# A change to a kernel

A Trainium2 kernel in raw Bass. Each change is traced through the code before it is run; then its result is given, and at the end why.

## The inputs

From the reference program:

~~~python
D_MODEL = 1024
BATCH = 1
SEQ = 512
DEPTH = 2
CHUNK = 64
Q_BLOCK = 128
N_HEADS = 8
QK_NOPE_DIM = 128
QK_ROPE_DIM = 64
V_HEAD_DIM = 128
Q_LORA_RANK = 512
KV_LORA_RANK = 256
ROPE_THETA = 10000.0
MAX_POS_OFFSET = 16384
CONV_WIDTH = 3
D_FF = ((8 * D_MODEL // 3 + 255) // 256) * 256
RMS_EPS = 1e-6
N_MLA_LAYERS = (DEPTH + 1) // 2
N_CONV_LAYERS = DEPTH // 2
MLA_IN_DIM = Q_LORA_RANK + KV_LORA_RANK + QK_ROPE_DIM
kernel_name = "hybrid_mla_shortconv_swiglu_trunk"
_drawn_inputs = setup_inputs
def setup_inputs(seed: int = 0) -> dict:
    key = jax.random.key(seed)
    ks = jax.random.split(key, 24)
    def w(k, shape, fan_in):
        return jax.random.normal(k, shape, jnp.float32) * (fan_in ** -0.5)
    def gain(k, shape):
        return 1.0 + 0.05 * jax.random.normal(k, shape, jnp.float32)
    x = jax.random.normal(ks[0], (BATCH, SEQ, D_MODEL), jnp.float32)
    offset = jax.random.randint(ks[1], (BATCH, 1), 0, MAX_POS_OFFSET, dtype=jnp.int32)
    positions = (offset + jnp.arange(SEQ, dtype=jnp.int32)[None, :]).astype(jnp.int32)
    L_a, L_b = N_MLA_LAYERS, N_CONV_LAYERS
    return {
        "x": x,
        "positions": positions,
        "mla_norm": gain(ks[2], (L_a, D_MODEL)),
        "mla_w_in": w(ks[3], (L_a, D_MODEL, MLA_IN_DIM), D_MODEL),
        "mla_g_cq": gain(ks[4], (L_a, Q_LORA_RANK)),
        "mla_g_ckv": gain(ks[5], (L_a, KV_LORA_RANK)),
        "mla_w_uq": w(ks[6], (L_a, Q_LORA_RANK, N_HEADS * (QK_NOPE_DIM + QK_ROPE_DIM)), Q_LORA_RANK),
        "mla_w_ukv": w(ks[7], (L_a, KV_LORA_RANK, N_HEADS * (QK_NOPE_DIM + V_HEAD_DIM)), KV_LORA_RANK),
        "mla_w_o": w(ks[8], (L_a, N_HEADS * V_HEAD_DIM, D_MODEL), N_HEADS * V_HEAD_DIM),
        "conv_norm": gain(ks[9], (L_b, D_MODEL)),
        "conv_w_in": w(ks[10], (L_b, D_MODEL, 3 * D_MODEL), D_MODEL),
        "conv_w": w(ks[11], (L_b, CONV_WIDTH, D_MODEL), CONV_WIDTH),
        "conv_w_out": w(ks[12], (L_b, D_MODEL, D_MODEL), D_MODEL),
        "ffn_norm": gain(ks[13], (DEPTH, D_MODEL)),
        "ffn_w_gate": w(ks[14], (DEPTH, D_MODEL, D_FF), D_MODEL),
        "ffn_w_up": w(ks[15], (DEPTH, D_MODEL, D_FF), D_MODEL),
        "ffn_w_down": w(ks[16], (DEPTH, D_FF, D_MODEL), D_FF),
        "final_norm": gain(ks[17], (D_MODEL,)),
    }
def setup_inputs(seed=0):
    import zlib
    import numpy as np
    out = dict(_drawn_inputs(seed))
    spreads = {}
    factors = {'mla_norm': 3.256,
     'mla_g_cq': 5.611,
     'mla_g_ckv': 3.639,
     'ffn_norm': 3.196,
     'conv_norm': 4.398}
    for name, (base, spread) in spreads.items():
        noise = np.random.default_rng([zlib.crc32(name.encode()), seed]).standard_normal(out[name].shape)
        drawn = base * np.exp(spread * noise) if base else spread * noise
        out[name] = __import__('jax').numpy.asarray(drawn.astype(out[name].dtype))
    for name, factor in factors.items():
        out[name] = (out[name] * factor).astype(out[name].dtype)
    return out
~~~

## The kernel

This version passes the check below. Parts that the changes do not touch are left out, as marked.

~~~python
from collections import Counter
from contextlib import ExitStack, contextmanager
import math
import numpy as np
import concourse.bass as bass
from concourse import mybir
F32 = mybir.dt.float32
F32R = mybir.dt.float32r
I32 = mybir.dt.int32
ALU = mybir.AluOpType
ACT = mybir.ActivationFunctionType
AX_X = mybir.AxisListType.X
ds = bass.ds
P = 128
SEQ = 512
TOK = SEQ // P
D = 1024
KD = D // P
HEADS, NOPE, ROPE, VDIM = 8, 128, 64, 128
QRANK, KVRANK = 512, 256
KQ, KKV = QRANK // P, KVRANK // P
D_FF = (8 * D // 3 + 255) // 256 * 256
KF = D_FF // P
CONV = 3
# ... lines 25 to 27 left out
SLOT = KD * 2 * P
PAIRS = HEADS // 2
DOWN_K = [range(0, 8), range(8, 16), range(16, KF)]
# ... lines 31 to 41 left out
FREQ, SIGN, HALF_PI, HEAD_MASK = N_VEC, N_VEC + 1, N_VEC + 2, N_VEC + 3
N_COLS = N_VEC + 5
# ... lines 44 to 47 left out
PT = [VV + TOK * 2 * VDIM, VV + TOK * 2 * VDIM + TOK * PT_STEP + P]
MASK_Q = PT[1] + TOK * PT_STEP + P
# ... lines 50 to 74 stand in the diff
X_PIECES = ((0, 1), (1, 2), (2, 4), (4, 6), (6, KD))
WARM_UP = 13
# ... lines 77 to 79 left out
W_O_BANKS, DOWN_BANKS, CONV_OUT_BANKS = ((4, 5), (2, 6)), ((4, 5), (6, 7)), ((0, 1), (2, 3))
GATE_BANK, UP_BANK = 4, 0
ROUND_USES = dict(b0=6, b1=3, b2=3, b3=3, b4=2, b5=2, b6=2, b7=4)
PROB = [[h * 1280 + x for x in (0, 128, 384, 768)] for h in range(2)]
def two_pi_parts():
    rest, parts = 2 * math.pi, []
# ... lines 86 to 91 left out
class Tally:
    def __init__(self):
        self.base, self.here, self.per, self.i = Counter(), Counter(), {}, None
    def add(self, name, k=1):
        self.here[name] += k
        return self.now(name)
    def now(self, name):
        n = self.base[name] + self.here[name]
        per = self.per.get(name, 0)
        return n if self.i is None or not per else self.i * per + n
    @contextmanager
    def loop(self, engine, rounds, **per):
        self.base, self.here = self.base + self.here, Counter()
        with engine.Fori(0, rounds) as i:
            self.per, self.i = per, i
            yield i
            assert dict(+self.here) == per, (dict(self.here), per)
        self.base += Counter({k: v * rounds for k, v in per.items()})
        self.here, self.per, self.i = Counter(), {}, None
# ... lines 111 to 116 left out
def build(nc, x, head_in, positions, weights_in, out):
    with ExitStack() as ctx:
        def sb(name, cols, dt=F32):
            return ctx.enter_context(nc.sbuf_tensor(name, [P, cols], dt))
        def sem(name):
            return ctx.enter_context(nc.semaphore(name))
        head = sb("head", -(-(N_COLS + KD * SEQ) // 16) * 16)
        vec, xT = head[:, 0:N_COLS], head[:, N_COLS:N_COLS + KD * SEQ]
        arena_at = nc.sbuf_base
        sb("arena", ARENA // 4)
        assert arena_at % 64 == 0 and nc.sbuf_base == arena_at + ARENA
# ... lines 128 to 134 stand in the diff
        inner, inner_lo = placed("inner", INNER_AT, KF * SEQ, F32), placed("inner_lo", INNER_AT, KF * SEQ)
        inner_hi = placed("inner_hi", INNER_HI_AT, KF * SEQ)
# ... lines 137 to 148 stand in the diff
        acc = sb("acc", SEQ)
        ident, ones = sb("ident", P), sb("ones", P)
        row_max, exp_bias, row_sum, row_inv = (placed(n, SOFTMAX_AT + 32 * i, 8, F32)
                                               for i, n in enumerate(("row_max", "exp_bias", "row_sum", "row_inv")))
        numbers = sb("numbers", 9 * TOK + 2)
        (token_rms, token_sum, x_scale, x_scale2, latent_sum, latent_rms, latent_scale, query_sum, query_scale) = (
            numbers[:, k * TOK:(k + 1) * TOK] for k in range(9))
# ... lines 156 to 162 stand in the diff
        x_tokens = [work[:, j % 3 * D:(j % 3 + 1) * D] for j in range(TOK)]
        query_squares = [acc[:, :], sq[:, :], work[:, 3 * SEQ:4 * SEQ], work[:, 4 * SEQ:5 * SEQ]]
# ... lines 165 to 175 left out
        def gain(name, m):
            return vec[:, ds(m + VEC[name], 1)] if not isinstance(m, int) else vec[:, VEC[name] + m:VEC[name] + m + 1]
# ... lines 178 to 196 left out
        drained = [sem(f"drained{b}") for b in range(8)]
        operand_ready = sem("operand_ready")
        hi_taken = sem("hi_taken")
        squared = sem("squared")
# ... lines 201 to 211 left out
        silu_done = sem("silu_done")
# ... lines 213 to 229 left out
        formed = [sem(f"formed{s}") for s in range(2)]
        sums_hi = [sem(f"sums_hi{s}") for s in range(2)]
# ... lines 232 to 238 stand in the diff
        block = ctx.enter_context(nc.Block())
        @block.sync
        def _(sp):
            T = Tally()
            def load_x(i):
                cols = slice(N_COLS + X_PIECES[i][0] * SEQ if i else 0, N_COLS + X_PIECES[i][1] * SEQ)
                sp.dma_start(head[:, cols], head_in[:, cols]).then_inc(x_loaded[i], 16)
# ... lines 246 to 249 left out
            def loads(c0, rounds, sizes):
                per = len(sizes)
# ... lines 252 to 293 left out
        def _(pool):
# ... lines 295 to 297 left out
            def do(instruction):
                instruction.then_inc(own, 1)
                n[0] += 1
                pool.wait_ge(own, n[0])
# ... lines 302 to 320 left out
            def split(s, n=SLOT):
                pool.wait_ge(hi_split[s], T.add(f"slot{s}") - 1)
                pool.tensor_tensor(w_lo[s][:, 0:n], raw[s][:, 0:n], w_hi[s][:, 0:n], ALU.subtract).then_inc(w_split[s], 1)
# ... lines 324 to 334 left out
        def _(pe):
            T = Tally()
            def open_bank(b):
                wait(pe, drained[b], T.add(f"b{b}") - 1)
            def taken(b):
                pe.wait_ge(drained[b], T.now(f"b{b}"))
            def product(o, lhs, rhs, start, stop):
                pe.matmul(o, lhs[0], rhs[0], start=start, stop=False, skip_group_check=True)
                pe.matmul(o, lhs[0], rhs[1], start=False, stop=False, skip_group_check=True)
                return pe.matmul(o, lhs[1], rhs[0], start=False, stop=stop, skip_group_check=True)
# ... lines 345 to 350 stand in the diff
                if first:
                    for b in banks:
                        open_bank(b)
# ... lines 354 to 360 stand in the diff
                                     first and n == 0, last and n == len(ks) - 1)
                return mm
            def stat(b, tiles):
                if tiles:
                    pe.wait_ge(squares_added, T.add("added", tiles))
                open_bank(b)
                pe.matmul(bank[b][:, :], ones[:, :], acc[:, :], start=True, stop=True).then_inc(stat_summed, 1)
# ... lines 368 to 407 left out
            made = KD
# ... lines 409 to 519 left out
            early, half = range(HEADS - 2), (HEADS - 2) // 2
# ... lines 521 to 542 left out
            def winograd(s, b0):
# ... lines 544 to 554 left out
                block_product(p, blocks, 1, X_B11, True).then_inc(product_done[1], 1)
                pe.wait_ge(sums_split[s], T.add(f"sums{s}"))
                block_product(q, block_sums, 0, X_T1, True).then_inc(product_done[5], 1)
                block_product(r, blocks, 2, X_B21, True).then_inc(product_done[2], 1)
                pe.wait_ge(product_copied, T.add("copied"))
                block_product(p, block_sums, 1, X_T2, False).then_inc(product_done[6], 1)
                pe.wait_ge(product_copied, T.add("copied"))
                block_product(q, block_sums, 2, X_B22, False).then_inc(product_done[3], 1)
                block_product(t, blocks, 3, X_T4, True)
# ... lines 564 to 577 stand in the diff
                with T.loop(pe, 2, slot0=3, slot1=3, b4=1, b5=1, b6=1, b7=1):
                    for c in range(6):
                        banks, ks = DOWN_BANKS[c // 3], DOWN_K[c % 3]
                        if c % 3 < 2:
                            chunk(c % 2, banks, INNER, ks, c % 3 == 0, False, ready=made if c < 3 else None)
                        else:
                            pe.wait_ge(w_split[c % 2], T.add(f"slot{c % 2}"))
                            for m, b in enumerate(banks):
                                for n, k in enumerate(ks):
                                    if c < 3 and m == 0:
                                        pe.wait_ge(operand_ready, made + k + 1)
# ... lines 589 to 591 left out
            made = ffn(made)
            for c in range(12):
                chunk(c % 2, [2 * (c % 3), 2 * (c % 3) + 1], A, ready=made if c == 0 else None)
                if c == 0:
                    stat(6, KD)
            made += KD
            with T.loop(pe, 2, slot0=1, slot1=1, b0=1, b1=1, b2=1, b3=1):
                for s in range(2):
                    chunk(s, CONV_OUT_BANKS[s], CONV_IN, ready=made)
            made += KD
            made = ffn(made)
            for j in range(TOK):
                open_bank(j)
            for m in range(KD // 2, KD):
                pe.wait_ge(weighted, m + 1)
# ... lines 607 to 611 left out
            pe.wait_ge(squares_added, T.add("added", KD))
# ... lines 613 to 619 left out
        def _(act):
            T = Tally()
            def split(s, n=SLOT):
                k = T.add(f"slot{s}")
                act.wait_ge(raw_loaded[s], (k - 1) * 16)
                act.wait_ge(chunk_done[s], k - 1)
                act.activation(w_hi[s][:, 0:n], raw[s][:, 0:n], ACT.Copy).then_inc(hi_split[s], 1)
# ... lines 627 to 629 left out
            def token_rms_of(b, width):
                act.wait_ge(stat_summed, T.add("stat"))
                act.activation(token_rms[:, :], bank[b][:, 0:TOK], ACT.Sqrt, bias=eps[:, 0:1], scale=1.0 / width).then_inc(drained[b], 1)
            def take(dst, src, scale=1.0):
                act.activation(dst, src, ACT.Copy, scale=scale).then_inc(hi_taken, 1)
            def square(src, dst, ring):
                if ring:
                    wait(act, squares_added, max(0, T.add("added") - ring))
                act.activation(dst, src, ACT.Square).then_inc(squared, 1)
# ... lines 639 to 647 stand in the diff
                        if m == m0:
                            act.wait_ge(x_loaded[i], 16)
                    take(tile(a_hi, m), tile(xT, m), gain("mla_norm", m))
            def first_split(i):
                act.wait_ge(piece_loaded[i], 16)
                act.activation(piece(w_hi, i), piece(raw, i), ACT.Copy).then_inc(piece_hi, 1)
# ... lines 654 to 707 left out
            for h in range(2):
                act.activation(tile(a_lo, KQ + KKV + h), tile(work, 2), ACT.Copy,
                               scale=vec[:, HEAD_MASK + h:HEAD_MASK + h + 1]).then_inc(key_ready, 1)
# ... lines 711 to 729 left out
            def exps(h):
                for qi in range(TOK):
                    act.wait_ge(max_ready, T.add("max"))
                    k, L = h * TOK + qi, (qi + 1) * P
                    act.activation(work[:, PROB[h][qi]:PROB[h][qi] + L], bank[qi][:, 0:L], ACT.Exp, bias=exp_bias[:, k:k + 1],
                                   scale=query_scale[:, qi:qi + 1], accum_out=row_sum[:, k:k + 1]).then_inc(drained[qi], 1)
# ... lines 736 to 774 left out
            split(1)
            exps(1)
            normalised(1)
# ... lines 778 to 798 stand in the diff
                act.wait_ge(chunk_done[s], k - 1)
                act.activation(block_hi[s][:, :], raw[s][:, :], ACT.Copy).then_inc(hi_split[s], 1)
            def sums_hi_of(s):
                act.activation(s_hi[s][:, :], sums, ACT.Copy).then_inc(sums_hi[s], 1)
            def copy(g, n):
                b = (GATE_BANK, UP_BANK)[g] + (n == 5)
                act.wait_ge(product_done[n], T.add(f"p{n}"))
                act.activation(copies[g][(1, 5, 6).index(n)], bank[b][:, 0:HT], ACT.Copy).then_inc(product_copied, 1)
            def copy_last(g):
                b = (GATE_BANK, UP_BANK)[g]
                act.wait_ge(drained[b + 2], T.add(f"b{b + 2}"))
                act.wait_ge(chunk_done[g], T.now(f"slot{g}"))
                act.activation(copies[g][0], bank[b][:, 0:HT], ACT.Copy).then_inc(drained[b], 1)
# ... lines 812 to 828 stand in the diff
                blocks_hi(0)
# ... lines 830 to 879 stand in the diff
                    for b in range(2):
                        act.wait_ge(drained[4 + b], T.add(f"b{4 + b}"))
                        act.activation(tile(work, 2 + b), tile(work, 4 + b), ACT.Copy,
                                       scale=tap(CONV - 1, c // 3 * 2 + b)).then_inc(taps_started, 1)
                split(c % 2)
# ... lines 885 to 891 stand in the diff
            for j in range(TOK):
                act.wait_ge(tokens_turned, j + 1)
                act.activation(y_half(j, 1), bank[j][:, :], ACT.Copy, scale=query_scale[:, j:j + 1]).then_inc(right_ready, 1)
        @block.vector
        def _(v):
            T = Tally()
            def do(instruction):
                instruction.then_inc(step, 1)
                T.add("step")
            def settle():
                v.wait_ge(step, T.now("step"))
            def drain(b, instruction):
                instruction.then_inc(drained[b], 1)
                T.add(f"b{b}")
            def ready(instruction):
                instruction.then_inc(operand_ready, 1)
                T.add("operand")
            def all_ready():
                v.wait_ge(operand_ready, T.now("operand"))
            def landed(*banks):
                for b in banks:
                    v.wait_ge(drained[b], T.now(f"b{b}"))
            def done(s):
                v.wait_ge(chunk_done[s], T.now(f"slot{s}"))
            def split(s, n=SLOT):
                v.wait_ge(hi_split[s], T.add(f"slot{s}") - 1)
                v.tensor_tensor(w_lo[s][:, 0:n], raw[s][:, 0:n], w_hi[s][:, 0:n], ALU.subtract).then_inc(w_split[s], 1)
# ... lines 919 to 930 stand in the diff
                do(v.memset(acc[:, :], 0.0))
                settle()
            def add_squares(buffers):
                for buf in buffers:
                    wait(v, squares_added, T.now("added"))
                    v.wait_ge(squared, T.add("squared"))
                    T.add("added")
                    v.tensor_tensor(acc[:, :], acc[:, :], buf, ALU.add).then_inc(squares_added, 1)
            def inverse_rms(b):
                v.wait_ge(rms_done, T.add("rms"))
                drain(b, v.reciprocal(rstd[:, :], bank[b][:, :]))
                landed(b)
            def scaled(m, b):
# ... lines 944 to 1050 left out
            def rotary_queries():
                taken()
                taken()
                rest = sq[:, :]
# ... lines 1055 to 1130 left out
            turned(0, range(TOK))
            turned(1, range(TOK))
# ... lines 1133 to 1152 stand in the diff
                a21, a11, a12, a22 = blocks
                v.wait_ge(raw_loaded[s], T.now(f"slot{s}") * 16)
                wait(v, sums_split[1 - s], T.now(f"sums{1 - s}"))
                do(v.tensor_tensor(s1, a21, a22, ALU.add))
                settle()
                do(v.tensor_tensor(s2, s1, a11, ALU.subtract))
                do(v.tensor_tensor(a21, a11, a21, ALU.subtract))
                settle()
                v.tensor_tensor(s4, a12, s2, ALU.subtract).then_inc(formed[s], 1)
            def forms_split(s):
                v.wait_ge(hi_split[s], T.add(f"slot{s}") - 1)
# ... lines 1164 to 1223 stand in the diff
                b = (GATE_BANK, UP_BANK)[g] + 2
                drain(b, v.tensor_tensor(dst(0, 0), bank[b][:, 0:HT], copies[g][0], ALU.add))
            def top_right(g, dst):
                v.wait_ge(product_copied, T.add("copied", 2))
                v.wait_ge(product_done[3], T.add("p3"))
                b = (GATE_BANK, UP_BANK)[g] + 1
                drain(b, v.tensor_tensor(dst(0, 1), bank[b][:, 0:HT], copies[g][2], ALU.add))
# ... lines 1231 to 1236 left out
            def inner_product(f, m, banks):
                landed(*banks)
                v.wait_ge(silu_done, T.add("silu"))
                t = at(inner, f + m)
                v.tensor_tensor(t, t, tile(work, 3 + m), ALU.mult).then_inc(inner_ready, 1)
                T.add("inner")
            def winograd_round(f, last=False):
                def up_half(m, half):
                    return inner[:, ds(f * SEQ + (m * SEQ + half * HT), HT)]
                forms_split(1)
                top_left(0, gate_half)
# ... lines 1248 to 1254 stand in the diff
                    forms_split(0)
                top_left(1, up_half)
                if last:
                    inner_rests(range(2))
                else:
                    forms(1)
# ... lines 1261 to 1267 stand in the diff
                for b in range(2):
                    do(v.tensor_copy(at(u_hi, f + b), tile(work, w + b)))
                settle()
                for b in range(2):
                    ready(lo(at(u_lo, f + b), tile(work, w + b), at(u_hi, f + b)))
            def inner_rests(ms):
# ... lines 1274 to 1288 stand in the diff
                    for m in ms:
                        v.tensor_scalar(final_x(m), tile(xT, m), gain("final_norm", m), None, ALU.mult).then_inc(weighted, 1)
                def down_round(m, last):
                    for c in range(6):
                        if c % 3 == 2:
# ... lines 1294 to 1312 stand in the diff
                            v.wait_ge(w_split[c % 2], T.now(f"slot{c % 2}"))
                        if last and c == 2:
                            weigh(range(KD // 2))
# ... lines 1316 to 1338 stand in the diff
                done(c % 2)
                if c == 0:
                    inverse_rms(6)
# ... lines 1342 to 1364 left out
                for b in range(2):
                    do(v.tensor_tensor(B[b], B[b], y[b], ALU.mult))
# ... lines 1367 to 1374 stand in the diff
            for j in range(TOK):
                v.wait_ge(tokens_turned, TOK + j + 1)
                v.tensor_scalar(y_half(j, 0), bank[TOK + j][:, :], query_scale[:, j:j + 1], None, ALU.mult).then_inc(left_ready, 1)
def columns(w, cols):
    return w.reshape(-1, P, w.shape[1])[:, :, cols].transpose(1, 0, 2).reshape(P, -1)
def block_order(chunk):
    a = chunk.reshape(P, K_PAIRS, 2, 2, P)
    return np.concatenate([a[:, :, k, m].reshape(P, -1) for k, m in ((0, 1), (0, 0), (1, 0), (1, 1))], axis=1)
def weight_stream(w):
# ... lines 1384 to 1391 left out
    def pair(weight, h, parts):
# ... lines 1393 to 1399 left out
    for layer in range(2):
        if layer == 1:
# ... lines 1402 to 1404 left out
            for m in range(KD // 2):
                yield columns(w["conv_w_out"][0], span(m * 2 * P))
# ... lines 1407 to 1413 stand in the diff
def kernel(**inputs):
    import concourse.bacc as bacc
# ... lines 1416 to 1419 left out
    for c, chunk in enumerate(chunks):
# ... lines 1421 to 1438 left out
    result = run_bass_kernel_spmd(nc, [arrays], core_ids=[0])
    return result.results[0]["out"][None]
~~~

## The check

Each version is built for the chip and then run in the instruction-level simulator with its race detector on. The run must end, and the outputs must be finite and agree with the reference within bounds. A version can fail by a data race, a semaphore race, a deadlock, NaN or inf, wrong values, a read of memory that it has not written, or a refusal by the build. The simulator fills memory that was never written with NaN and refuses most reads of bytes that still belong to an earlier tile. The race detector takes semaphore waits and drains, with what follows from them, as order. Queue order serves between TensorE's matmuls and transposes, except in the row-tile case below; on another engine it does not order a compute instruction's write after an earlier compute instruction's read, whatever the distance. It also counts as data races, when nothing orders them, two engines on one PSUM bank and 32-partition quadrant, reads included; two matmuls from different row tiles of one tiling mode into one bank and quadrant; and two Pool instructions in which different Q7 cores both read or both write the same 16 partitions, the cores being counted from each operand's start partition. A wait on an engine's compute instruction covers its earlier compute instructions. Most reads of SBUF or PSUM bytes last written under another tensor's name are refused, padding included.

## Change 1, to the kernel above

~~~diff
--- before.py
+++ after.py
@@ -50,25 +50,24 @@
 MASK_K = MASK_Q + P
 MID_TILES = (MASK_K + P) // SEQ
 CKV = (HEADS - KKV) * SEQ
-PLAIN_ROUNDS = 3
 K_PAIRS = KD // 2
 HT = SEQ // 2
 BLOCK = K_PAIRS * P
-X_B11, X_B21, X_B22, X_T1, X_T2, X_T3, X_T4, X_FORMS = range(8)
+X_B11, X_B12, X_B21, X_B22, X_T1, X_T2, X_T3, X_T4, X_FORMS = range(9)
 X_PAIR = X_FORMS * HT
 TILE_BYTES = SEQ * 4
 PHASE = 256
-SUMS_AT = [32, 6 * TILE_BYTES + 32]
-FORMS_AT = 12 * TILE_BYTES + 64
-INNER_AT = 40 * TILE_BYTES + PHASE
-BLOCK_OFF = 32 // 4
-INNER_HI_AT = 0
-FFN_IN_AT = INNER_AT + 2 * PLAIN_ROUNDS * TILE_BYTES
-MIXER_IN_AT = KF * TILE_BYTES
-CONV_AT = HEAD_OUT_AT = (0, KD * TILE_BYTES)
-SIN_AT, SQ_AT, SOFTMAX_AT = 16 * TILE_BYTES, 17 * TILE_BYTES, 18 * TILE_BYTES
-MID_AT = [(38 + i * MID_TILES) * TILE_BYTES for i in range(2)]
-ARENA = (38 + 2 * MID_TILES) * TILE_BYTES
+PLACE = 32
+SUMS_AT = [0, 6 * TILE_BYTES]
+FORMS_AT = 12 * TILE_BYTES + PLACE
+INNER_AT = FORMS_AT + 2 * K_PAIRS * X_PAIR * 4
+INNER_HI_AT = PLACE
+HELD = 5
+MIXER_IN_AT = 2 * MID_TILES * TILE_BYTES + PLACE
+MID_AT = [i * MID_TILES * TILE_BYTES + PLACE for i in range(2)]
+CONV_AT = HEAD_OUT_AT = (INNER_AT, INNER_AT + KD * TILE_BYTES)
+SIN_AT, SQ_AT, SOFTMAX_AT = (INNER_AT + (2 * KD + i) * TILE_BYTES for i in range(3))
+ARENA = INNER_AT + KF * TILE_BYTES
 PI_BELOW = 3.1415925
 ROUND = 1.5 * 2.0 ** 23
 FIRST_PIECES = ((0, 0, 256), (0, 256, 512), (0, 512, 1024), (0, 1024, 2048), (1, 0, KR_N))
@@ -128,7 +127,6 @@
         def placed(name, at, cols, dt=F32R):
             return nc.alloc_sbuf_tensor_at(name, [P, cols], dt, offset=arena_at + at)
         a_hi, a_lo = (placed(n, MIXER_IN_AT + i * KD * TILE_BYTES, KD * SEQ) for i, n in enumerate(("a_hi", "a_lo")))
-        f_hi, f_lo = (placed(n, FFN_IN_AT + i * KD * TILE_BYTES, KD * SEQ) for i, n in enumerate(("f_hi", "f_lo")))
         mid_hi, mid_lo = (placed(n, at, MID_TILES * SEQ) for n, at in zip(("mid_hi", "mid_lo"), MID_AT))
         oo_hi, oo_lo = (placed(n, at, HEADS * SEQ) for n, at in zip(("oo_hi", "oo_lo"), HEAD_OUT_AT))
         u_hi, u_lo = (placed(n, at, KD * SEQ) for n, at in zip(("u_hi", "u_lo"), CONV_AT))
@@ -137,12 +135,12 @@
         x_hi, x_lo = (placed(n, FORMS_AT + i * K_PAIRS * X_PAIR * 4, K_PAIRS * X_PAIR) for i, n in enumerate(("x_hi", "x_lo")))
         s_hi, s_lo = ([placed(f"{n}{s}", SUMS_AT[s] + i * 3 * BLOCK * 4, 3 * BLOCK) for s in range(2)]
                       for i, n in enumerate(("s_hi", "s_lo")))
-        x_form = [placed(f"x_form{i}", SUMS_AT[i], X_PAIR + HT, F32) for i in range(2)]
+        x_form = [placed(f"x_form{i}", SUMS_AT[i], X_PAIR, F32) for i in range(2)]
         sin, sq = placed("sin", SIN_AT, SEQ, F32), placed("sq", SQ_AT, SEQ, F32)
         raw = [sb(f"raw{s}", SLOT) for s in range(2)]
-        split_slots = [sb(f"split{s}", 2 * SLOT + (PHASE // 4, 2 * BLOCK_OFF)[s], F32R) for s in range(2)]
-        w_hi, w_lo = ([t[:, i * SLOT:(i + 1) * SLOT] for t in split_slots] for i in range(2))
-        block_hi, block_lo = ([t[:, BLOCK_OFF + i * SLOT:BLOCK_OFF + (i + 1) * SLOT] for t in split_slots] for i in range(2))
+        split_slots = [sb(f"split{s}", 2 * SLOT + (PHASE, PLACE)[s] // 4, F32R) for s in range(2)]
+        block_hi, block_lo = ([t[:, i * SLOT:(i + 1) * SLOT] for t in split_slots] for i in range(2))
+        w_hi, w_lo = ([t[:, PLACE // 4 + i * SLOT:PLACE // 4 + (i + 1) * SLOT] for t in split_slots] for i in range(2))
         work = sb("work", 6 * SEQ)
         cos = sb("cos", SEQ)
         rstd = sb("rstd", SEQ)
@@ -156,7 +154,7 @@
         eps, act_scratch = numbers[:, 9 * TOK:9 * TOK + 1], numbers[:, 9 * TOK + 1:9 * TOK + 2]
         bank = [ctx.enter_context(nc.psum_tensor(f"bank{b}", [P, SEQ], F32)) for b in range(8)]
         A, MID, HEAD_OUT = (a_hi, a_lo), (mid_hi, mid_lo), (oo_hi, oo_lo)
-        FFN_IN, CONV_IN, INNER, X = (f_hi, f_lo), (u_hi, u_lo), (inner_hi, inner_lo), (x_hi, x_lo)
+        CONV_IN, INNER, X = (u_hi, u_lo), (inner_hi, inner_lo), (x_hi, x_lo)
         LATENT = tuple(t[:, CKV:CKV + KKV * SEQ] for t in HEAD_OUT)
         def tile(t, m, n=SEQ):
             return t[:, m * SEQ:m * SEQ + n]
@@ -232,7 +230,8 @@
         sums_split = [sem(f"sums_split{s}") for s in range(2)]
         product_done = {n: sem(f"product{n}_done") for n in (1, 2, 3, 5, 6)}
         product_copied = sem("product_copied")
-        x_formed, x_hi_made, x_split = sem("x_formed"), sem("x_hi_made"), sem("x_split")
+        x_scaled, x_formed, x_hi_made, x_split = sem("x_scaled"), sem("x_formed"), sem("x_hi_made"), sem("x_split")
+        gate_scaled, result_added = sem("gate_scaled"), sem("result_added")
         inner_ready = sem("inner_ready")
         step = sem("step")
         own = sem("own")
@@ -345,6 +344,9 @@
             def slot(s, c0):
                 return w_hi[s][:, c0:c0 + P], w_lo[s][:, c0:c0 + P]
             def operand(buf, k):
+                if buf is X:
+                    c = k // 2 * X_PAIR + k % 2 * SEQ
+                    return x_hi[:, c:c + SEQ], x_lo[:, c:c + SEQ]
                 return tile(buf[0], k), tile(buf[1], k)
             def chunk(s, banks, buf, ks=range(KD), first=True, last=True, ready=None, n0=0):
                 pe.wait_ge(w_split[s], T.add(f"slot{s}"))
@@ -354,7 +356,9 @@
                 k_tiles(s, banks, buf, ks, first, last, ready, n0).then_inc(chunk_done[s], 1)
             def k_tiles(s, banks, buf, ks, first, last, ready=None, n0=0):
                 for n, k in enumerate(ks):
-                    if ready is not None:
+                    if ready is not None and buf is X:
+                        pe.wait_ge(x_split, ready + k // 2 * 2 + 1)
+                    elif ready is not None:
                         pe.wait_ge(operand_ready, ready + k + 1)
                     for m, b in enumerate(banks):
                         mm = product(bank[b][:, :], slot(s, ((n0 + n) * len(banks) + m) * P), operand(buf, k),
@@ -564,14 +568,11 @@
                 pe.wait_ge(product_copied, T.add("copied"))
                 block_product(p, blocks, 0, X_T3, False).then_inc(chunk_done[s], 1)
             def ffn(made):
-                for f in range(PLAIN_ROUNDS):
-                    chunk(0, [0, 1], FFN_IN, ready=None if f else made)
-                    if f == 0:
-                        stat(4, KD)
-                    chunk(1, [2, 3], FFN_IN)
-                made += KD
-                pe.wait_ge(x_split, T.add("x", K_PAIRS))
-                with T.loop(pe, KF // 2 - PLAIN_ROUNDS, slot0=1, slot1=1, sums0=1, sums1=1, copied=6,
+                chunk(0, [0, 1], X, ready=T.now("x"))
+                stat(4, KD)
+                chunk(1, [2, 3], X)
+                pe.wait_ge(x_split, T.add("x", 2 * K_PAIRS))
+                with T.loop(pe, KF // 2 - 1, slot0=1, slot1=1, sums0=1, sums1=1, copied=6,
                             b0=1, b1=1, b2=1, b3=1, b4=1, b5=1, b6=1, b7=1):
                     winograd(0, GATE_BANK)
                     winograd(1, UP_BANK)
@@ -639,9 +640,6 @@
             def banks_used(uses):
                 for b, n in uses.items():
                     T.add(b, n)
-            def square_drained(b, src, dst, ring):
-                act.wait_ge(drained[b], T.add(f"b{b}"))
-                square(src, dst, ring)
             def take_x(ms):
                 for m in ms:
                     for i, (m0, _) in enumerate(X_PIECES):
@@ -778,21 +776,45 @@
             turned(0, range(TOK))
             turned(1, range(TOK))
             banks_used(dict(b0=6, b1=2, b2=2, b3=3, b6=1, b7=4))
-            def residuals(banks, per, sizes, last=False):
+            def residuals(banks, per, sizes, last=False, norm=None):
                 chunks = KD // 2 * per
                 for c in range(chunks):
-                    pair = c // per
+                    pair, s = c // per, c % 2
+                    if norm:
+                        x_operands(pair, banks[pair % len(banks)], norm, lambda: split(s, sizes[0]))
+                        continue
                     if not last or c < chunks - 2:
-                        split(c % 2, sizes[c % len(sizes)])
+                        split(s, sizes[c % len(sizes)])
                     if c % per == per - 1:
                         for h, b in enumerate(banks[pair % len(banks)]):
-                            square_drained(b, tile(xT, 2 * pair + h), tile(work, 4 + h), 2)
-            def silu(m, b):
-                act.wait_ge(drained[b], T.add(f"b{b}"))
+                            act.wait_ge(result_added, T.add("result"))
+                            T.add(f"b{b}")
+                            square(tile(xT, 2 * pair + h), tile(work, 4 + h), 2)
+            def x_operands(k, banks, norm, split_next):
+                buf, half = x_form[k % 2], X_PAIR // 2
+                def part_hi(n):
+                    cols = slice(k * X_PAIR + n * half, k * X_PAIR + (n + 1) * half)
+                    act.activation(x_hi[:, cols], buf[:, n * half:(n + 1) * half], ACT.Copy).then_inc(x_hi_made, 1)
+                if k == 0:
+                    split_next()
+                if k > 1:
+                    act.wait_ge(x_split, T.now("x") + 2 * (k - 1))
+                for h, b in enumerate(banks):
+                    act.wait_ge(drained[b], T.add(f"b{b}"))
+                    act.activation(tile(buf, h), tile(xT, 2 * k + h), ACT.Copy, scale=gain(norm, 2 * k + h)).then_inc(x_scaled, 1)
+                act.wait_ge(x_scaled, T.add("scaled", 2))
+                part_hi(0)
+                for h in range(2):
+                    square(tile(xT, 2 * k + h), tile(work, 4 + h), 2)
+                if k > 0:
+                    split_next()
+                act.wait_ge(x_formed, T.add("formed_x"))
+                part_hi(1)
+                if k == K_PAIRS - 1:
+                    T.add("x", 2 * K_PAIRS)
+            def silu(m):
+                act.wait_ge(gate_scaled, T.add("gated"))
                 act.activation(tile(work, 3 + m), tile(work, 3 + m), ACT.Silu).then_inc(silu_done, 1)
-            def x_hi_of(k):
-                act.wait_ge(x_formed, T.add("x"))
-                act.activation(x_hi[:, k * X_PAIR:(k + 1) * X_PAIR], x_form[k % 2][:, 0:X_PAIR], ACT.Copy).then_inc(x_hi_made, 1)
             def blocks_hi(s):
                 k = T.add(f"slot{s}")
                 act.wait_ge(formed[s], T.add(f"formed{s}"))
@@ -812,17 +834,19 @@
                 T.add(f"b{b}")
             def inner_his(ms, ready):
                 for m in ms:
-                    if m >= 2 * PLAIN_ROUNDS:
-                        act.wait_ge(inner_ready, ready + m + 1)
+                    if m > 1:
+                        act.wait_ge(inner_ready, ready + m - 1)
                     take(tile(inner_hi, m), tile(inner, m))
             def gate(copy_first=False):
                 if copy_first:
                     copy(0, 1)
+                    copy(0, 5)
                 blocks_hi(1)
                 if not copy_first:
                     copy(0, 1)
                 sums_hi_of(1)
-                copy(0, 5)
+                if not copy_first:
+                    copy(0, 5)
                 copy(0, 6)
                 copy_last(0)
             def up():
@@ -830,50 +854,42 @@
                 copy(1, 1)
                 sums_hi_of(0)
                 copy(1, 5)
-                silu(0, GATE_BANK + 1)
-                silu(1, GATE_BANK + 3)
+                silu(0)
+                silu(1)
                 copy(1, 6)
                 copy_last(1)
             def ffn(layer):
                 idle_sqrt()
                 rms(4, D)
-                for f in range(PLAIN_ROUNDS):
-                    if f < PLAIN_ROUNDS - 1:
-                        split(0)
-                    act.wait_ge(drained[1], T.add("b1"))
-                    for m in range(2):
-                        act.activation(tile(work, 3 + m), tile(work, 3 + m), ACT.Silu).then_inc(silu_done, 1)
-                    if f < PLAIN_ROUNDS - 1:
-                        x_hi_of(2 * f)
-                        split(1)
-                        x_hi_of(2 * f + 1)
-                    else:
-                        blocks_hi(0)
-                        sums_hi_of(0)
-                banks_used(dict(b0=PLAIN_ROUNDS, b2=PLAIN_ROUNDS, b3=PLAIN_ROUNDS, b4=1))
-                rest = KF // 2 - PLAIN_ROUNDS
+                blocks_hi(0)
+                sums_hi_of(0)
+                act.wait_ge(drained[1], T.add("b1"))
+                for m in range(2):
+                    act.activation(tile(work, 3 + m), tile(work, 3 + m), ACT.Silu).then_inc(silu_done, 1)
+                banks_used(dict(b0=1, b2=1, b3=1, b4=1))
+                rest = KF // 2 - 1
                 gate(copy_first=True)
                 up()
-                with T.loop(act, rest - 2, slot0=1, slot1=1, formed0=1, formed1=1, p1=2, p5=2, p6=2, b0=1, b2=1, b4=1, b5=1, b6=1, b7=1):
+                with T.loop(act, rest - 2, slot0=1, slot1=1, formed0=1, formed1=1, p1=2, p5=2, p6=2, gated=2, b0=1, b2=1, b4=1, b6=1):
                     gate()
                     up()
                 gate()
                 split(0)
                 copy(1, 1)
                 copy(1, 5)
-                silu(0, GATE_BANK + 1)
-                silu(1, GATE_BANK + 3)
-                ready = layer * (KF - 2 * PLAIN_ROUNDS) - 2 * PLAIN_ROUNDS
+                silu(0)
+                silu(1)
+                ready = layer * (KF - 2)
                 inner_his(range(2), ready)
                 copy(1, 6)
-                inner_his(range(2, 6), ready)
+                inner_his(range(2, HELD), ready)
                 copy_last(1)
-                inner_his(range(6, 12), ready)
+                inner_his(range(HELD, 12), ready)
                 split(1)
                 inner_his(range(12, KF), ready)
-                banks_used({f"b{UP_BANK + b}": rest for b in (1, 3)})
+                banks_used({f"b{b}": rest for g in (GATE_BANK, UP_BANK) for b in (g + 1, g + 3)})
                 residuals(DOWN_BANKS, 3, DOWN_AHEAD, layer == 1)
-            residuals(W_O_BANKS, 1, [SLOT])
+            residuals(W_O_BANKS, 1, [SLOT], norm="ffn_norm0")
             ffn(0)
             for c in range(12):
                 if c % 3 == 2:
@@ -885,7 +901,7 @@
                 if c == 0:
                     rms(6, D)
             banks_used(dict(b0=4, b1=4, b2=4, b3=4, b6=1))
-            residuals(CONV_OUT_BANKS, 1, [SLOT])
+            residuals(CONV_OUT_BANKS, 1, [SLOT], norm="ffn_norm1")
             ffn(1)
             token_rms_of(7, D)
             act.wait_ge(token_scaled, 1)
@@ -919,12 +935,11 @@
             def at(t, m):
                 return t[:, ds(m * SEQ, SEQ)]
             def normed(name, ms):
-                hi, rest = A if name == "conv_norm" else FFN_IN
                 for m in ms:
-                    do(v.tensor_scalar(at(hi, m), at(xT, m), gain(name, m), None, ALU.mult))
+                    do(v.tensor_scalar(at(a_hi, m), at(xT, m), gain(name, m), None, ALU.mult))
                 settle()
                 for m in ms:
-                    ready(v.scalar_tensor_tensor(at(rest, m), at(xT, m), gain(name, m), at(hi, m).bitcast(F32),
+                    ready(v.scalar_tensor_tensor(at(a_lo, m), at(xT, m), gain(name, m), at(a_hi, m).bitcast(F32),
                                                  ALU.mult, ALU.subtract))
             def clear_acc():
                 wait(v, squares_added, T.now("added"))
@@ -1133,20 +1148,48 @@
             heads((HEADS - 2) * SEQ)
             def add_result(b, m):
                 drain(b, v.tensor_tensor(at(xT, m), bank[b][:, :], at(xT, m), ALU.add))
-            def next_operands(banks, ms, name):
-                landed(*banks)
+            def add_scaled(b, m):
+                t = tile(work, b % 2)
+                drain(b, v.tensor_tensor(t, bank[b][:, :], rstd[:, :], ALU.mult))
+                landed(b)
+                v.tensor_tensor(at(xT, m), t, at(xT, m), ALU.add).then_inc(result_added, 1)
+                T.add("result")
+            def added():
+                v.wait_ge(result_added, T.now("result"))
+            def next_operands(ms, name):
+                added()
                 if name:
                     normed(name, ms)
                 add_squares([tile(work, 4), tile(work, 5)])
-            def conv_out():
-                with T.loop(v, 2, slot0=1, slot1=1, b0=1, b1=1, b2=1, b3=1, step=4, squared=4, added=4, operand=4) as i:
-                    for s in range(2):
-                        banks, ms = (2 * s, 2 * s + 1), [i * 4 + (2 * s + k) for k in range(2)]
-                        done(s)
-                        for b, m in zip(banks, ms):
-                            add_result(b, m)
-                        next_operands(banks, ms, "ffn_norm1")
-                        split(s)
+            def x_forms(k):
+                buf = x_form[k % 2]
+                b11, b12, b21, b22, t1, t2, t3, t4 = (buf[:, n * HT:(n + 1) * HT] for n in range(X_FORMS))
+                v.wait_ge(x_scaled, T.add("scaled", 2))
+                do(v.tensor_tensor(t1, b12, b11, ALU.subtract))
+                do(v.tensor_tensor(t3, b22, b12, ALU.subtract))
+                settle()
+                do(v.tensor_tensor(t2, b22, t1, ALU.subtract))
+                settle()
+                v.tensor_tensor(t4, b21, t2, ALU.subtract).then_inc(x_formed, 1)
+            def x_rest_of(k, n):
+                half = X_PAIR // 2
+                cols, own = slice(k * X_PAIR + n * half, k * X_PAIR + (n + 1) * half), slice(n * half, (n + 1) * half)
+                v.wait_ge(x_hi_made, T.add("x"))
+                v.tensor_tensor(x_lo[:, cols], x_form[k % 2][:, own], x_hi[:, cols], ALU.subtract).then_inc(x_split, 1)
+            def mixer_out(all_banks):
+                for c in range(K_PAIRS):
+                    banks = all_banks[c % 2]
+                    done(c % 2)
+                    for h, b in enumerate(banks):
+                        add_result(b, 2 * c + h)
+                    if c == 0:
+                        split(0)
+                    x_forms(c)
+                    x_rest_of(c, 0)
+                    add_squares([tile(work, 4), tile(work, 5)])
+                    if c > 0:
+                        split(c % 2)
+                    x_rest_of(c, 1)
             def forms(s):
                 blocks = [raw[s][:, k * BLOCK:(k + 1) * BLOCK] for k in range(4)]
                 s1, s2, s4 = (sums[:, k * BLOCK:(k + 1) * BLOCK] for k in range(3))
@@ -1164,60 +1207,23 @@
                 v.tensor_tensor(block_lo[s][:, :], raw[s][:, :], block_hi[s][:, :], ALU.subtract).then_inc(w_split[s], 1)
                 v.wait_ge(sums_hi[s], T.add(f"sums{s}"))
                 v.tensor_tensor(s_lo[s][:, :], sums, s_hi[s][:, :], ALU.subtract).then_inc(sums_split[s], 1)
-            def x_forms(name, k):
-                buf = x_form[k % 2]
-                def form(n):
-                    return buf[:, n * HT:(n + 1) * HT]
-                b11, b21, b22, t1, t2, t3, t4, b12 = (form(n) for n in range(X_FORMS + 1))
-                halves = buf[:, :].rearrange("p (n c) -> p n c", c=HT)[:, 0:X_FORMS + 1:X_FORMS, :]
-                if k > 1:
-                    v.wait_ge(x_split, T.now("x") - 1)
-                do(v.scalar_tensor_tensor(halves, tile(xT, 2 * k).rearrange("p (n c) -> p n c", c=HT), gain(name, 2 * k),
-                                          rstd[:, :].rearrange("p (n c) -> p n c", c=HT), ALU.mult, ALU.mult))
-                do(v.scalar_tensor_tensor(buf[:, X_B21 * HT:(X_B22 + 1) * HT], tile(xT, 2 * k + 1), gain(name, 2 * k + 1),
-                                          rstd[:, :], ALU.mult, ALU.mult))
-                settle()
-                do(v.tensor_tensor(t1, b12, b11, ALU.subtract))
-                do(v.tensor_tensor(t3, b22, b12, ALU.subtract))
-                settle()
-                do(v.tensor_tensor(t2, b22, t1, ALU.subtract))
-                settle()
-                v.tensor_tensor(t4, b21, t2, ALU.subtract).then_inc(x_formed, 1)
-            def x_forms_split(k):
-                v.wait_ge(x_hi_made, T.add("x"))
-                cols = slice(k * X_PAIR, (k + 1) * X_PAIR)
-                v.tensor_tensor(x_lo[:, cols], x_form[k % 2][:, 0:X_PAIR], x_hi[:, cols], ALU.subtract).then_inc(x_split, 1)
-            def plain_round(f, name):
+            def plain_round():
+                forms(0)
                 done(0)
-                all_ready()
-                if f == 0:
-                    inverse_rms(4)
-                landed(2, 3)
+                inverse_rms(4)
                 scaled(3, 0)
                 scaled(4, 1)
-                if f > 0:
-                    x_forms_split(2 * f - 1)
-                if f < PLAIN_ROUNDS - 1:
-                    split(0)
-                    x_forms(name, 2 * f)
-                else:
-                    forms(0)
+                forms_split(0)
+                forms(1)
+                done(1)
                 for b in range(2):
                     v.wait_ge(silu_done, T.add("silu"))
-                    do(v.tensor_tensor(tile(work, 3 + b), tile(work, 3 + b), rstd[:, :], ALU.mult))
-                settle()
-                if f == PLAIN_ROUNDS - 1:
-                    forms_split(0)
-                    forms(1)
-                done(1)
-                for b in range(2):
-                    drain(2 + b, v.tensor_tensor(tile(inner, 2 * f + b), bank[2 + b][:, :], tile(work, 3 + b), ALU.mult))
-                if f == PLAIN_ROUNDS - 1:
-                    landed(2, 3)
-                else:
-                    x_forms_split(2 * f)
-                    split(1)
-                    x_forms(name, 2 * f + 1)
+                    drain(2 + b, v.tensor_tensor(tile(inner, b), bank[2 + b][:, :], tile(work, 3 + b), ALU.mult))
+                landed(2, 3)
+            def gate_times_rms(m, banks):
+                landed(*banks)
+                t = tile(work, 3 + m)
+                v.tensor_tensor(t, t, rstd[:, :], ALU.mult).then_inc(gate_scaled, 1)
             def top_left(g, dst):
                 v.wait_ge(product_copied, T.add("copied"))
                 v.wait_ge(product_done[2], T.add("p2"))
@@ -1248,7 +1254,9 @@
                 if not last:
                     forms(0)
                 top_right(0, gate_half)
+                gate_times_rms(0, (GATE_BANK + 1, GATE_BANK + 2))
                 bottom(0, gate_half)
+                gate_times_rms(1, (GATE_BANK + 3,))
                 if last:
                     split(0)
                 else:
@@ -1261,7 +1269,7 @@
                 top_right(1, up_half)
                 inner_product(f, 0, (UP_BANK + 1, UP_BANK + 2))
                 if last:
-                    inner_rests(range(2, 6))
+                    inner_rests(range(2, HELD))
                 bottom(1, up_half)
                 inner_product(f, 1, (UP_BANK + 3,))
             def inner_operands(f, w):
@@ -1274,15 +1282,14 @@
                 for m in ms:
                     taken()
                     ready(lo(tile(inner_lo, m), tile(inner, m), tile(inner_hi, m)))
-            def ffn(norm, name):
-                for f in range(PLAIN_ROUNDS):
-                    plain_round(f, norm)
-                with T.loop(v, KF // 2 - PLAIN_ROUNDS - 1, slot0=1, slot1=1, sums0=1, sums1=1, copied=6, p2=2, p3=2, silu=2,
+            def ffn(name):
+                plain_round()
+                with T.loop(v, KF // 2 - 2, slot0=1, slot1=1, sums0=1, sums1=1, copied=6, p2=2, p3=2, silu=2,
                             inner=2, step=8, b0=1, b1=1, b2=1, b3=1, b4=1, b5=1, b6=1, b7=1) as i:
-                    winograd_round(i * 2 + 2 * PLAIN_ROUNDS)
+                    winograd_round(i * 2 + 2)
                 winograd_round(KF - 2, last=True)
                 clear_acc()
-                inner_rests(range(6, 12))
+                inner_rests(range(HELD, 12))
                 split(1)
                 inner_rests(range(12, KF))
                 def weigh(ms):
@@ -1294,19 +1301,19 @@
                             pair = c // 3
                             banks, ms = DOWN_BANKS[pair], [m + (2 * pair + k) for k in range(2)]
                             v.wait_ge(tile_summed, T.add("summed"))
-                            add_result(banks[0], ms[0])
+                            add_scaled(banks[0], ms[0])
                             if last and pair == 1:
-                                landed(banks[0])
+                                added()
                                 weigh([ms[0]])
                                 add_squares([tile(work, 4)])
                             done(c % 2)
-                            add_result(banks[1], ms[1])
+                            add_scaled(banks[1], ms[1])
                             if last and pair == 1:
-                                landed(banks[1])
+                                added()
                                 weigh([ms[1]])
                                 add_squares([tile(work, 5)])
                             else:
-                                next_operands(banks, ms, name)
+                                next_operands(ms, name)
                         if not (last and c >= 4):
                             split(c % 2, DOWN_AHEAD[c])
                         if last and c in (2, 3):
@@ -1316,23 +1323,14 @@
                         if last and c == 3:
                             weigh(range(KD // 2, KD - 2))
                 if name:
-                    with T.loop(v, 2, slot0=3, slot1=3, summed=2, b4=1, b5=1, b6=1, b7=1, step=4, squared=4, added=4, operand=4) as i:
+                    with T.loop(v, 2, slot0=3, slot1=3, summed=2, result=4, b4=1, b5=1, b6=1, b7=1, step=4, squared=4, added=4, operand=4) as i:
                         down_round(i * 4, False)
                 else:
                     down_round(0, False)
                     down_round(4, True)
             clear_acc()
-            for c in range(4):
-                banks, ms = W_O_BANKS[c % 2], (2 * c, 2 * c + 1)
-                done(c % 2)
-                for b, m in zip(banks, ms):
-                    add_result(b, m)
-                if c == 0:
-                    split(0)
-                next_operands(banks, ms, "ffn_norm0")
-                if c > 0:
-                    split(c % 2)
-            ffn("ffn_norm0", "conv_norm")
+            mixer_out(W_O_BANKS)
+            ffn("conv_norm")
             for c in range(12):
                 m, part = c // 3 * 2, c % 3
                 all_ready()
@@ -1367,8 +1365,8 @@
                 settle()
                 inner_operands(m, 0)
                 split(c % 2)
-            conv_out()
-            ffn("ffn_norm1", None)
+            mixer_out(CONV_OUT_BANKS)
+            ffn(None)
             v.wait_ge(drained[7], T.add("b7"))
             v.reciprocal(query_scale[:, :], token_rms[:, :]).then_inc(token_scaled, 1)
             v.wait_ge(token_scaled, 1)
@@ -1407,7 +1405,7 @@
         for f in range(KF // 2):
             for part in ("ffn_w_gate", "ffn_w_up"):
                 chunk = columns(w[part][layer], span(f * 2 * P))
-                yield chunk if f < PLAIN_ROUNDS else block_order(chunk)
+                yield block_order(chunk) if f else chunk
         for m in range(KD // 2):
             for ks in DOWN_K:
                 yield columns(w["ffn_w_down"][layer][ks[0] * P:(ks[-1] + 1) * P], span(m * 2 * P))
~~~

### Trace

1. The hunks, in order.
- Constants: PLAIN_ROUNDS goes; X_FORMS = 8, X_PAIR = 2048; new PLACE, HELD = 5; every arena offset moves.
- f_hi, f_lo and FFN_IN removed; x_form sized X_PAIR; block_* and w_* swap offsets inside split_slots.
- New semaphores x_scaled, gate_scaled, result_added.
- PE: `operand` reads x_hi/x_lo; k_tiles waits on x_split; one plain round on X, then 10 winograd rounds.
- ACT: residuals waits result_added; new x_operands; silu waits gate_scaled; inner_his, gate, ffn recounted.
- DVE: normed writes only a_hi/a_lo; add_scaled, x_forms, x_rest_of, mixer_out, gate_times_rms; one plain_round; loop tallies.
- Host: block_order for f > 0.

2. Layout in bytes (TILE_BYTES 2048, BLOCK 512). s_hi0 0..6144, s_lo0 6144..12288, s_hi1 12288..18432, s_lo1 18432..24576. x_form0 0..8192, x_form1 12288..20480. FORMS_AT = 24608; x_hi 24608..57376, x_lo 57376..90144. INNER_AT = 90144, ARENA = 135200. inner_hi 32..45088, tile m starting at 32 + 2048m. u_hi/oo_hi 90144..106528, u_lo/oo_lo up to 122912, sin/sq/softmax up to about 127100. MID_TILES rests on left-out lines; a_hi/a_lo (32768 bytes) stay below INNER_AT if MID_TILES ≤ 13. The space total cannot be formed.

3. x_form against its aliases. Does the ACT write `tile(buf, h)` overtake readers of mid bytes? It waits `drained[b]`, raised by DVE add_result after `done(c % 2)`, a wait on a PE instruction later than all attention or conv-in matmuls. Reuse for k = 2: ACT waits x_split ≥ base + 2, i.e. x_rest_of(0, 1), covering DVE's earlier reads of x_form0; that DVE instruction waited x_hi_made, covering ACT's reads. DVE's t1..t4 writes follow the x_scaled wait. Closed. In layer 1, T.now("x") is 8 after the `T.add("x", 8)` of layer 0, matching 8 x_split increments.

4. x counts. x_hi_made per k: part 0, part 1; DVE waits 1, 2, …, 8 in the same order. PE needs part 0 of pair k//2 (b11,b12 = tile 2k, b21,b22 = tile 2k+1, columns 0..1023), wait ready + 1, 3, 5, 7: increments 1, 3, 5, 7 are the part-0 ones. `pe.wait_ge(x_split, T.add("x", 8))` covers the t-forms before winograd. x_hi/x_lo are written under their own names before the first read.

5. Deadlock in mixer_out? k = 0: ACT split(0), wait drained, scaled, part_hi(0), squares, wait x_formed, part_hi(1). DVE add_result, split(0), x_forms, x_rest_of(0,0), add_squares, x_rest_of(0,1). Each wait is met by an earlier step of the other. k = 1: ACT split(1) follows its squares, DVE split(1) follows add_squares; same order. k = 2, 3 load the FFN plain chunks; ACT's split waits chunk_done of W_O chunk 2 or 3, which need earlier splits and the bank drains of add_result at k = 0 and 1. No cycle appears.

6. sums over x_form. ACT sums_hi_of(0) writes s_hi0 over x_form0, last read by DVE x_rest_of(2,1) and x_forms(2). blocks_hi(0) before it waits formed[0] from forms(0), a later DVE instruction. s_lo0 (DVE, 6144..) over x_form0 bytes: forms_split waits sums_hi[0], an ACT instruction downstream of formed[0]. s_hi1/s_lo1 follow formed[1] likewise. `sums` itself is defined in left-out lines. forms(0) now precedes done(0): it edits raw[0], whose load wait is raw_loaded[0] at T.now("slot0")·16; raw is not read by PE at this stage. blocks_hi(0) overwrites split slot 0 after `chunk_done[s] ≥ k - 1`, the plain gate chunk. Ordered.

7. inner_hi over live data in the last round. `inner_his(range(2))` writes 32..4128 in s_hi0; it follows copy(1,5), a wait on a winograd(1) product, so winograd(0) is finished. range(2, 5) writes up to 10272, still slot-0 sums. Tile 5 ends at 12320, 32 bytes into s_hi1, which HELD = 5 holds back until after copy_last(1), which waits chunk_done[1]. Tiles 12..21 cover x_hi from 24608, also after that wait. The inner_ready wait: 20 increments a layer, tile m is increment m − 1, ready = 20·layer; tile 21 needs 20. Consistent. Tiles 0, 1 come from plain_round, covered through later drains.

8. inner over u/oo/sq. plain_round writes inner tiles 0, 1 at 90144 after done(1) of the plain up chunk, later than W_O/conv-out reads. The conv loop writes u_hi over inner_lo, read by down matmuls; down_round's `done` waits on the last chunk precede it, and `added()` follows.

9. rstd arithmetic. Plain round: gate scaled by `scaled(3,0)` (body left out), Silu, times unscaled up. Winograd: gate times rstd, Silu, times unscaled up. All inner tiles lack one per-token rstd, applied in add_scaled on the down result; tokens lie on the free axis, so the scale commutes. rstd is next overwritten by inverse_rms(6) in the conv loop, after all add_scaled drains and `landed(b)`. If `scaled` wrote as before, the old code multiplied by rstd after Silu as the second factor, now moved. Values agree.

10. add_scaled temporaries. t = work tile 0 or 1 by b % 2. Pair 0: b4 → tile 0, b5 → tile 1, then `added()` in next_operands. Pair 1: b6 writes tile 0 after that wait. Last pair: `added()` after each. The write-after-read is closed. The first write of tile 0 follows readers of `copies`, whose placement is left out; the last round's `landed` calls and clear_acc's `settle` lie between. Read-after-write on t is closed by `landed(b)`.

11. gate_times_rms. m = 0 waits banks 5, 6: top_right drains 5, top_left drains 6. It rewrites work tile 3 in place; earlier readers (inner_product of the previous round) are DVE instructions covered by the wait on later drains. m = 1 waits bank 7, drained in `bottom` (left out), as inner_product's (UP_BANK + 3,) mirrors. top_left(0) writes tile 3 after the previous inner_product read: forms_split(1) waits sums_hi[1], sums_hi_of(1) follows blocks_hi(1) waiting formed[1]; forms(1) was issued before inner_product(f,0), so that path does not cover it. copy(0,1) waits product1 of winograd(0), which opens banks only by drains; the ordering here lies in unchanged, partly left-out lines, and in the first round `landed(2, 3)` closes it.

12. Tallies. ACT loop: gated 2, b4/b6/b0/b2 from copy_last, b5/b7 now added by banks_used with rest = 10. ACT residuals add b counts once per bank as before; result 8 a layer on both sides. DVE down loop: result 4, step 4, operand 4. The removed `landed(2, 3)` and `all_ready()` guarded multi-round reuse and f_hi; neither remains. PE `made` drops KD per ffn, matching the removed normed increments, while `made += KD` after conv-out counts the 8 u operands.

13. gate(copy_first) order: copy(0,1), copy(0,5), then blocks_hi(1). product 5 needs sums_split[0] from plain_round's forms_split(0), which needs only blocks_hi(0) and sums_hi_of(0), issued earlier. Silu needs drained[1], before forms_split(0). No cycle.

14. No fault follows from the printed lines. The riskiest new access is inner_hi tile 5 reaching into s_hi1, closed by `inner_his(range(HELD, 12), ready)` standing after copy_last(1)'s chunk_done wait. Residual risk lies in SBUF space and left-out placements. The forecast is a pass.

Verdict before the run: it passes the check (chance of passing: 62 in 100).

### Result

The version passed the check.

## Why change 1 passed

A near version failed with a data race:

~~~text
RaceCondition: Single-core race (core 0)
READ(inner_lo_58) without proper synchronization with prior op WRITE(inner_lo_58) which is DVE instruction #1006, but this READ is only synchronized with DVE instructions through #1004.
Prior Instruction I-5830 : DVE TensorTensor wait:S[hi_taken]>=102 out=[dt.float32r@inner_lo_58_set:[[11264, 128], [1, 512]]] in=[dt.float32@inner_57_set:[[11264, 128], [1, 512]], dt.float32r@inner_hi_59_set:[[11264, 128], [1, 512]]] op=AluOpType.subtract  update:S[operand_ready]++1
[cut]
~~~

From that version to this one:

~~~diff
--- before.py
+++ after.py
@@ -600,4 +600,5 @@
                 for s in range(2):
                     chunk(s, CONV_OUT_BANKS[s], CONV_IN, ready=made)
+            made += KD
             made = ffn(made)
             for j in range(TOK):
~~~

The rule comes from the code: PE's `made` must equal the number of `operand_ready` increments DVE has issued before a stage, because the down loop waits for `operand_ready` to reach `made + k + 1` before reading inner tile k (through `ready=made` in `k_tiles` for tiles 0 to 15, directly for tiles 16 to 21). The change moved this count. The FFN input no longer goes through `normed`, so `made += KD` left `ffn`, and `mixer_out` calls no `ready`. The increments of `inner_operands` remain: 2 per pair, 4 pairs, 8 in all. The `made += KD` after the `CONV_OUT_BANKS` loop counts them.

The near version lacks that line, so in layer 1 `made` is 8 short. The wait for tile 0 is then met by the first u operand's increment, long past. The message shows a READ of `inner_lo_58` unordered against I-5830, a DVE subtract that waits `hi_taken`, writes 512 columns of `inner_lo` from `inner` and `inner_hi`, and raises `operand_ready`: the body of `inner_rests`. The reader is cut from the message; it is likely a down matmul of layer 1 on tile 0. Its order reaching only DVE #1004, two short of #1006, fits: the `w_split[0]` wait in `chunk` ties PE to DVE's `split(0)` of the last round, which is followed by the drain of `top_left(1, up_half)` and then by the `inner_lo` write of tile 0. On a chip such a matmul could read `inner_lo` before it is written (not run).

The trace in hindsight. Step 12 decided it: "`made += KD` after conv-out counts the 8 u operands", the very line the near version lacks. Steps 4 and 7 recount correctly, and so do the offsets of step 2; its bound on `MID_TILES` is one too tight, since 2·14·2048 + 32 + 32768 = 90144 ends exactly at `INNER_AT`, so 14 also fits.

Step 10 holds: the printed readers of `copies` are DVE instructions, and the `settle()` of `clear_acc` waits on a later DVE memset, which covers them.

Steps 6, 9, 10 and 11 rested on left-out lines (`sums`, `scaled`, `copies`, `bottom`), and step 11 left the `top_left(0)` write after `inner_product` open for later rounds. The pass settles the SBUF space; these and the rstd arithmetic it settles in the simulator only.

To carry over. When a change removes or moves producer increments of a semaphore that another engine counts by hand, as `made` counts `operand_ready`, recount the increments stage by stage and check that each `made += KD` that stays or goes still matches a block of `ready` calls.
